# A change to a kernel

A Trainium2 kernel in raw Bass. Each change is traced through the code before it is run; then its result is given, and at the end why.

## The inputs

From the reference program:

~~~python
D_MODEL = 1024
BATCH = 1
SEQ = 256
DEPTH = 2
HEAD_DIM = 64
MIX_WIDTH = D_MODEL
DIFF_WIDTH = MIX_WIDTH // 2
MOBA_WIDTH = MIX_WIDTH - DIFF_WIDTH
DIFF_HEADS = DIFF_WIDTH // (2 * HEAD_DIM)
DIFF_V_DIM = 2 * HEAD_DIM
MOBA_HEADS = MOBA_WIDTH // HEAD_DIM
PROJ_WIDTH = 3 * DIFF_WIDTH + 3 * MOBA_WIDTH
N_BIAS_HEADS = DIFF_HEADS + MOBA_HEADS
D_FF = ((8 * D_MODEL // 3 + 127) // 128) * 128
CONV_WIDTH = 3
DIFF_Q_BLOCK = 128
MOBA_BLOCK = 256
MOBA_TOPK = 3
MOBA_Q_CHUNK = 64
REL_BUCKETS = 32
REL_MAX_EXACT = REL_BUCKETS // 2
REL_MAX_DISTANCE = 1024
NORM_EPS = 1e-6
GRID_W = 64
CTX_LEN = 256
MIX_WIDTH_2 = D_MODEL
A_HEADS = MIX_WIDTH_2 // (2 * HEAD_DIM)
A_WIDTH = A_HEADS * HEAD_DIM
DECAY_LORA = 64
ICLR_LORA = 64
GATE_LORA = 128
B_HEADS = MIX_WIDTH_2 // (2 * HEAD_DIM)
B_KV_HEADS = 2
WINDOW = 128
BLOCK = 128
C_HEADS = MIX_WIDTH_2 // (2 * HEAD_DIM)
NA_KH = 8
NA_KW = 16
NA_QC = 16
NA_KC = 32
D_HEADS = MIX_WIDTH_2 // (2 * HEAD_DIM)
D_KV_HEADS = 2
def setup_inputs(seed=0):
    out = dict(first_inputs(seed))
    for name, value in second_inputs(seed + 1).items():
        if name != "x":
            out[name + "_2"] = value
    return out
def setup_inputs(seed=0):
    import zlib
    import numpy as np
    out = dict(_drawn_inputs(seed))
    spreads = {}
    factors = {'ln_attn_g': 3.881,
     'qk_norm_g': 5.699,
     'diff_subln_g': 6.801,
     'ln_ffn_g': 4.736,
     'conv_b': 4.69,
     'g_post_mix_2': 13.652,
     'g_pre_ff_2': 11.17,
     'g_post_ff_2': 16.459,
     'a_w2_2': 22.273,
     'a_a0_2': 6.065,
     'a_gn_w_2': 24.531,
     'a_gn_b_2': 56.944,
     'b_sink_2': 45.798,
     'c_rpb_2': 10.391,
     'd_q_gain_2': 8.0,
     'd_k_gain_2': 8.0,
     'a_k_k_2': 2.757,
     'a_r_k_2': 4.145}
    for name, (base, spread) in spreads.items():
        noise = np.random.default_rng([zlib.crc32(name.encode()), seed]).standard_normal(out[name].shape)
        drawn = base * np.exp(spread * noise) if base else spread * noise
        out[name] = __import__('jax').numpy.asarray(drawn.astype(out[name].dtype))
    for name, factor in factors.items():
        out[name] = (out[name] * factor).astype(out[name].dtype)
    return out
~~~

## The kernel

This version passes the check below. Parts that the changes do not touch are left out, as marked.

~~~python
import math
from contextlib import ExitStack
import numpy as np
import concourse.bass as bass
from concourse import mybir
F32 = mybir.dt.float32
U8 = mybir.dt.uint8
R32 = mybir.dt.float32r
ALU = mybir.AluOpType
ACT = mybir.ActivationFunctionType
AX_X = mybir.AxisListType.X
P = 128
D = 1024
KT = D // P
SEQ = 256
TT = SEQ // P
DEPTH = 2
HD = 64
# ... lines 19 to 21 left out
FT = D_FF // P
# ... lines 23 to 26 left out
QUARTER = 32
# ... lines 28 to 96 left out
PARAM_GROUPS = [
# ... lines 98 to 107 left out
def first_and_second_block(nc, I, consts, out):
    with ExitStack() as ctx:
# ... lines 110 to 112 left out
        def sem(name):
            if name not in made:
                made[name] = ctx.enter_context(nc.semaphore(name))
            return made[name]
        h_lat = sb("h_lat", [P, TT, D])
        h_ctx = sb("h_ctx", [P, TT, D])
        pcol = sb("pcol", [P, len(PARAM_GROUPS), P])
# ... lines 120 to 125 left out
        bcast = sb("bcast", [P, 10])
# ... lines 127 to 130 left out
        arena = sb("arena", [P, n_arena + (HIGH + RAW) * SLOT])
# ... lines 132 to 144 left out
        ident, head_ones, flip64, ones = const("ident"), const("head_ones"), const("flip64"), const("ones")
# ... lines 146 to 151 left out
        class Region:
            def __init__(self, at=0, slots=0):
                self.at, self.end = at, n_arena + slots * SLOT
            def take(self, *shape):
                n = int(np.prod(shape))
                v = arena[:, self.at:self.at + n]
                self.at += n
                assert self.at <= self.end, self.at
                if len(shape) == 2:
                    v = v.rearrange("p (a b) -> p a b", a=shape[0])
                elif len(shape) == 3:
                    v = v.rearrange("p (a b c) -> p a b c", a=shape[0], b=shape[1])
                elif len(shape) == 4:
                    v = v.rearrange("p (a b c d) -> p a b c d", a=shape[0], b=shape[1], c=shape[2])
                return v
        param_at = {}
        for g, group in enumerate(PARAM_GROUPS):
# ... lines 169 to 180 left out
        def stage(key, acc=0, tr=0, sc=0, val=0, grp=0):
# ... lines 182 to 205 left out
        def wait_drained(eng, pool, f):
            _, _, drained = POOLS[pool]
            eng.wait_ge(drained[f % len(drained)], f // len(drained) + 1)
# ... lines 209 to 214 left out
        def r32(v):
# ... lines 216 to 220 left out
            width = edges[i + 1] - edges[i]
            return bass.AP(tensor=windows[i][:, :].tensor, offset=p0 * width + at - edges[i], ap=[[width, v.ap[0][1]]] + list(v.ap)[1:])
        def plan_tok(key, w, kts, f0, blocks, pieces=None):
# ... lines 224 to 326 left out
        def pairs(ncols):
# ... lines 328 to 432 left out
        qn = r1.take(2, 512)
        sq = r1.take(2, 512)
        at_att = r1.at
        prob = r1.take(2, 2, 512)
        probT = r1.take(2, 1024)
# ... lines 438 to 481 left out
        def norm_pool(pool, key, tts=range(TT)):
# ... lines 483 to 488 left out
        def norm_scale(dve, norm, tt):
# ... lines 490 to 492 left out
            if norm_n[key]:
                before = [k for k in norm_n if norm_n[k] == norm_n[key] - 1][0]
# ... lines 495 to 574 left out
        def tok_gemm(pe, key, f, kts, blocks, lhsT, ready=None, before=None, pieces=None):
            g = chunk_at[key]
            order = pieces or range(0, kts, 4)
            for b, tts in enumerate(blocks):
                for k0 in order:
                    w = parts(pe, g)
                    kn, width = chunks[g].shape[1], chunks[g].shape[2]
                    if ready:
                        ready(k0 + kn)
                    for n, tt in enumerate(tts):
                        if before:
                            before(b, k0, n)
                        ps = claim(pe, "acc", f + n) if k0 == order[0] else bank("acc", f + n)
                        for k in range(kn):
                            ins = mm3(pe, ps[:, 0:width], lhsT(k0 + k, tt), both(w, lambda v: v[:, k, :]),
# ... lines 590 to 596 left out
        def tok_walk(eng, ahead, key, kts, blocks, evacuate=None, last=True):
# ... lines 598 to 622 left out
        def feat_gemm(pe, key, f, n, rhs, start=0):
# ... lines 624 to 628 left out
                    x = rhs(kt)
                    ins = mm3(pe, ps[:, 0:x[0].shape[1]], both(w, lambda v: v[:, kt, (i % 2) * P:(i % 2 + 1) * P]), x,
                              kt == 0, kt == KT - 1)
                ins.then_inc(acc_full, 1)
# ... lines 633 to 647 stand in the diff
                self.sc = [sc_at[key] + u + (u // 2 + 1 if self.ada else 0) for u in range(n)]
                self.base = att_units[0]
                att_units[0] += n
                self.spread_units, self.split_units = featured_units
                featured_units[0] += len(self.featured)
                if self.halves:
                    featured_units[1] += len(self.featured)
                self.sunk = sunk_units[0]
                if sink:
                    sunk_units[0] += n
                self.neg_max, self.total, self.recip = (stats(2 * n) for _ in range(3))
                self.extra = stats(2 * n) if sink else None
                self.mix = stats(n) if neg_lam is not None else None
                self.tr, self.ada_tr, self.more = [], [], []
                f = tr_at[key]
                for u in range(n + 1):
                    if self.ada and u % 2 == 0 and u >= 2:
                        self.ada_tr.append(f)
                        f += 1
                    if u < n:
                        blocks = (1 if diff(u) else 2) * (width(u) // P)
                        self.tr.append(range(f, f + -(-blocks // 4)))
                        f += -(-blocks // 4)
                        if u < extra:
                            self.more.append(f)
                            f += 1
# ... lines 674 to 677 left out
            def values_at(self, u):
                return ("val", val_at[self.key] + u) if self.group is not None else ("sc", self.sc[u])
            def blocks(self, u):
                return [(m, kb) for m in range(1 if self.diff(u) else 2) for kb in range(self.width(u) // P)]
            def scores(self, pe, u):
                for m, f in enumerate(self.banks_of(u)):
                    ps = claim(pe, "acc", f)
                    pe.matmul(ps[:, 0:self.width(u)], self.q(u, m), self.k(u, m), start=True, stop=True).then_inc(acc_full, 1)
            def turn(self, pe, u):
                if u in self.featured:
                    for f in self.banks_of(u):
                        wait_drained(pe, "acc", f)
                else:
                    pe.wait_ge(att_comb, self.base + u + 1)
                b = self.blocks(u)
                for i, f in enumerate(self.tr[u]):
                    ps = claim(pe, "tr", f)
                    for n, (m, kb) in enumerate(b[4 * i:4 * i + 4]):
                        ins = pe.transpose(ps[:, n * P:(n + 1) * P], self.prob[:, u % 2, m, kb * P:(kb + 1) * P], ident)
                    ins.then_inc(tr_full, 1)
            def values(self, pe, u):
# ... lines 699 to 701 left out
                if u in self.featured:
# ... lines 703 to 705 left out
                for n, (m, kb) in enumerate(b):
                    x = self.v(u, m, kb)
                    e = x.shape[1]
                    ins = pe.matmul(ps[:, m * e:(m + 1) * e], self.probT[:, u % 2, n * P:(n + 1) * P], x,
                                    start=(kb == 0), stop=(kb == self.width(u) // P - 1))
                ins.then_inc(POOLS[self.values_at(u)[0]][1], 1)
            def values_by_feature(self, pe, u, ps):
                n = self.width(u) // P
                for kb in range(n):
# ... lines 715 to 724 stand in the diff
                self.scores(pe, 1)
                for u in range(self.n):
                    if self.ada:
                        ada_pe(pe, self, u // 2, u % 2)
                    if self.group is not None and u % 2 == 0:
                        group_pe(pe, self.group, u // 2)
# ... lines 731 to 734 left out
                    if self.ada and u and u % 2 == 0:
# ... lines 736 to 739 left out
                if self.ada:
                    ada_turn(pe, self, len(self.ada) - 1)
                self.values(pe, self.n - 1)
                if self.group is not None:
                    group_turn(pe, self.group, mod_row)
            def maxima(self, dve, u):
                w = self.width(u)
                ps = [filled(dve, "acc", f) for f in self.banks_of(u)]
                if self.bias:
                    for m in range(2):
                        b = self.bias(u, m)
# ... lines 751 to 753 left out
                        h = self.sink(u) + m if self.sink else None
# ... lines 755 to 760 left out
                if self.sink:
                    link(dve, ins)
                    h = self.sink(u)
# ... lines 764 to 766 left out
            def combine(self, dve, u):
                for f in self.banks_of(u):
                    wait_drained(dve, "acc", f)
                total, recip = self.total[:, 2 * u:2 * u + 2], self.recip[:, 2 * u:2 * u + 2]
                if self.sink:
                    dve.wait_ge(att_sunk, 2 * (self.sunk + u) + 2)
                    link(dve, dve.tensor_tensor(total, total, self.extra[:, 2 * u:2 * u + 2], ALU.add))
                ins = dve.reciprocal(recip, total)
                if self.diff(u):
                    link(dve, ins)
                    mix = self.mix[:, u:u + 1]
                    link(dve, dve.scalar_tensor_tensor(mix, total[:, 0:1], recip[:, 1:2], self.neg_lam, ALU.mult, ALU.mult))
                    w = self.width(u)
                    ins = dve.scalar_tensor_tensor(self.prob[:, u % 2, 0, 0:w], self.prob[:, u % 2, 1, 0:w], mix,
                                                   self.prob[:, u % 2, 0, 0:w], ALU.mult, ALU.add)
                ins.then_inc(att_comb, 1)
            def scaled_by_act(self, u):
                return self.group is not None and u < self.n - 2 and u not in self.featured
            def outputs_act(self, act, u):
                f = self.values_at(u)
                ps, y = filled(act, *f), self.y(u)
                for m in range(1 if self.diff(u) else 2):
                    c = slice(0, P) if self.diff(u) else slice(m * HD, (m + 1) * HD)
                    ins = act.activation(y[:, c], ps[:, c], ACT.Copy, scale=self.recip[:, 2 * u + m:2 * u + m + 1])
                ins.then_inc(drain(*f), 1)
            def outputs(self, dve, u):
                f = self.values_at(u)
                ps = filled(dve, *f)
                if self.diff(u):
                    ins = dve.tensor_scalar(self.y(u), ps[:, 0:P], self.recip[:, 2 * u:2 * u + 1], None, ALU.mult)
                else:
                    ins = dve.tensor_tensor(self.y(u).rearrange("p (m e) -> p m e", m=2),
# ... lines 799 to 804 stand in the diff
                ps, spread = filled(dve, *f), self.spread[:, i % n, :]
                if i and n == 1:
                    wait_drained(dve, *self.values_at(u - 1))
                dve.tensor_copy(spread, ps[:, P:2 * P]).then_inc(att_spread, 1)
                if i and self.halves:
                    self.low_by_feature(dve, u - 1)
                dve.wait_ge(att_spread, self.spread_units + i + 1)
                dve.tensor_tensor(self.turned(u)[-1], ps[:, 0:P], spread, ALU.mult).then_inc(drain(*f), 1)
            def high_by_feature(self, act, u):
                wait_drained(act, *self.values_at(u))
                hi, lo = self.turned(u)
                act.activation(r32(hi), lo, ACT.Copy).then_inc(att_high, 1)
            def low_by_feature(self, dve, u):
                hi, lo = self.turned(u)
                dve.wait_ge(att_high, self.split_units + self.featured.index(u) + 1)
                dve.tensor_tensor(r32(lo), lo, r32(hi), ALU.subtract).then_inc(att_low, 1)
            def vector(self, dve, hook=None):
                for u in range(self.n + 2):
# ... lines 823 to 826 left out
                    if u == self.n and self.following is not None:
                        ahead_dve(dve, self.following)
                    if u - 2 in self.featured:
# ... lines 830 to 832 left out
                    if self.ada and u % 2 == 1 and u >= 3:
# ... lines 834 to 838 left out
                if self.group is not None:
                    group_dve(dve, self.group)
            def exps(self, act, u):
                w = self.width(u)
                act.wait_ge(att_max, self.base + u + 1)
                if u >= 2:
                    act.wait_ge(tr_full, self.tr[u - 2][-1] + 1)
                for m, f in enumerate(self.banks_of(u)):
                    act.activation(self.prob[:, u % 2, m, 0:w], bank("acc", f)[:, 0:w], ACT.Exp,
                                   bias=self.neg_max[:, 2 * u + m:2 * u + m + 1], scale=-1.0 if self.bias else 1.0,
                                   accum_out=self.total[:, 2 * u + m:2 * u + m + 1]).then_inc(drain("acc", f), 1)
                if self.sink:
                    for m in range(2):
                        h = self.sink(u) + m
                        act.activation(self.extra[:, 2 * u + m:2 * u + m + 1], bcast[:, 2 + h:3 + h], ACT.Exp,
                                       bias=self.neg_max[:, 2 * u + m:2 * u + m + 1]).then_inc(att_sunk, 1)
# ... lines 855 to 894 left out
        def param_dmas(eng, groups, landed, part=slice(None)):
            eng.wait_ge(params_cleared, 2 if groups[-1] else 1)
            for g in groups:
                for i, (name, n) in list(enumerate(PARAM_GROUPS[g]))[part]:
# ... lines 899 to 902 left out
                    if name in HALF_ROWS:
                        eng.dma_start(prow[r:r + n, g, :].rearrange("n (two c) -> n two c", two=2),
                                      flat.rearrange("(n c) -> n c", c=HD).unsqueeze(1).broadcast_to([n, 2, HD])).then_inc(landed, 16)
# ... lines 906 to 933 left out
        def setup_pe(pe):
            pe.wait_ge(ident_landed, 16)
            pe.wait_ge(params_landed, 16 * len(PARAM_GROUPS[0]))
            pe.transpose(claim(pe, "tr", tr_at["params"])[:, 0:P], prow[:, 0, :], ident).then_inc(tr_full, 1)
        LATER_FILLS = [range(1, 4), range(4, len(PARAM_GROUPS))]
        def later_params_pe(pe):
            pe.wait_ge(later_params_landed, 16 * sum(len(group) for group in PARAM_GROUPS[1:]))
# ... lines 941 to 959 left out
        def setup_dve(dve):
            f = tr_at["params"]
            dve.tensor_copy(pcol[:, 0, :], filled(dve, "tr", f)[:, 0:P]).then_inc(drain("tr", f), 1)
# ... lines 963 to 965 left out
                dve.tensor_copy(pcol[:, groups[0]:groups[-1] + 1, :], filled(dve, "tr", f)[:, 0:n * P].rearrange("p (a b) -> p a b", a=n))\
# ... lines 967 to 982 left out
        def bcast_dve(dve):
            ps = filled(dve, "sc", sc_at["bcast"])
            dve.tensor_copy(bcast[:, :], ps[:, 0:10]).then_inc(bcast_set, 1)
            dve.wait_ge(bcast_set, 1)
            dve.tensor_scalar(neg_sink[:, :], bcast[:, 2:10], -1.0, None, ALU.mult).then_inc(drain("sc", sc_at["bcast"]), 1)
            f = sc_at["t5"]
            dve.tensor_copy(t5_vec[0:N_BIAS, :], filled(dve, "sc", f)[0:N_BIAS, 0:384]).then_inc(drain("sc", f), 1)
        def t5_dve(dve):
            dve.wait_ge(keep_landed, 16)
            dve.tensor_copy(pairs8[:, :, :].rearrange("p a b -> p (a b)"), const("pairs")).then_inc(pairs8_set, 1)
# ... lines 993 to 1007 left out
        def ada_pe(pe, att, i, n):
# ... lines 1009 to 1015 left out
            for k in range(4):
                rows = slice(k * QUARTER, (k + 1) * QUARTER)
                ins = pe.matmul(ps[rows, :], silu_c[:, 4 * n + k, :], w[:, k, :], start=(n == 0), stop=(n == 1),
                                tile_position=(0, k * QUARTER))
# ... lines 1020 to 1024 left out
        def ada_turn(pe, att, i):
            wait_drained(pe, "sc", att.ada_fill(i))
# ... lines 1027 to 1030 left out
        def ada_dve(dve, att, i):
            l, c = att.ada[i] // N_ADA, att.ada[i] % N_ADA
            ps = filled(dve, "tr", att.ada_tr[i])
            dve.tensor_tensor(mod[:, l, 4 * c:4 * c + 4, :], ps[:, 0:8].rearrange("p (a b) -> p a b", a=4),
                              col("b_ada_2", 6 * KT * l + 4 * c, 4).unsqueeze(2).broadcast_to([P, 4, 2]), ALU.add)\
               .then_inc(drain("tr", att.ada_tr[i]), 1)
# ... lines 1037 to 1050 left out
        def group_pe(pe, g, k):
# ... lines 1052 to 1057 left out
            for q in range(4):
                rows = slice(q * QUARTER, (q + 1) * QUARTER)
                ins = pe.matmul(ps[rows, :], silu_c[:, k, :], row_slots[i][:, q * 512:(q + 1) * 512], start=(k == 0), stop=(k == KT - 1),
                                tile_position=(0, q * QUARTER))
# ... lines 1062 to 1065 left out
        def group_turn(pe, g, row):
            wait_drained(pe, "grp", grp_at[("group", g)])
# ... lines 1068 to 1156 left out
        def qkv_dve(dve, l):
            g = chunk_at[("qkv", l)]
            for cb in range(6):
                ahead_dve(dve, g + 2 * cb + HIGH)
                if cb in QK:
# ... lines 1162 to 1167 left out
                    for tt in range(TT):
# ... lines 1169 to 1174 left out
                        dve.tensor_tensor(qn[:, tt, :].rearrange("p (h e) -> p h e", e=HD),
                                          bank("acc", f)[:, :].rearrange("p (h e) -> p h e", e=HD),
                                          qk_rs[:, c:c + 8].unsqueeze(2).broadcast_to([P, 8, HD]), ALU.mult).then_inc(drain("acc", f), 1)
# ... lines 1178 to 1184 left out
        def att1(l):
# ... lines 1186 to 1188 left out
            def bias(u, m):
# ... lines 1190 to 1194 left out
                return vv[:, 0, kb, p * P:(p + 1) * P] if p < 4 else vv[:, 1, kb, (2 * (p - 4) + m) * HD:(2 * (p - 4) + m + 1) * HD]
            def features(u):
                return tuple(v[:, u // 2, (u % 2) * P:(u % 2 + 1) * P] for v in yT1) if u >= 8 else None
            return Attention(("att1", l), 16,
# ... lines 1199 to 1205 stand in the diff
        sub_summed, sub_mean, sub_rstd, sub_scaled = sem("sub_summed"), sem("sub_mean"), sem("sub_rstd"), sem("sub_scaled")
        def subnorm_act(act, l, att):
            def hook(u):
                if 9 <= u <= 12:
                    for n in (2 * (u - 9), 2 * (u - 9) + 1):
                        wait_drained(act, *att.values_at(n))
# ... lines 1212 to 1216 left out
        def subnorm_dve(dve, l, att):
            def hook(u):
# ... lines 1219 to 1221 left out
                if u == 15:
                    dve.wait_ge(sub_rstd, l + 1)
                    for n in (6, 7):
                        wait_drained(dve, *att.values_at(n))
                    rs = sub_rs[:, :].rearrange("p (h t) -> p t h", t=TT)
                    for qt in range(TT):
                        y = y1[:, qt, 0:512].rearrange("p (h e) -> p h e", e=P)
                        dve.tensor_tensor(y, y, rs[:, qt, :].unsqueeze(2).broadcast_to([P, 4, P]), ALU.mult).then_inc(sub_scaled, 1)
# ... lines 1230 to 1235 stand in the diff
        def yT1_pe(pe, l):
            def hook(u):
                if u == 15:
                    pe.wait_ge(sub_scaled, TT * (l + 1))
                    for g in range(2):
                        f = tr_at[("yT1", l)] + g
                        ps = claim(pe, "tr", f)
                        for i in range(2):
                            for tt in range(TT):
                                kt = 2 * g + i
                                ins = pe.transpose(ps[:, i * SEQ + tt * P:i * SEQ + (tt + 1) * P], y1[:, tt, kt * P:(kt + 1) * P], ident)
# ... lines 1247 to 1261 left out
                dve.scalar_tensor_tensor(r32(lo), ps[:, :], sub_gain[:, l:l + 1], r32(hi), ALU.mult, ALU.subtract).then_inc(drain("tr", f), 1)
        def out1_pe(pe, l):
            for g in (0, 1):
                wait_drained(pe, "tr", tr_at[("yT1", l)] + g)
            tok_gemm(pe, ("out1", l), acc_at[("out1", l)], KT, [LAT] * 2,
                     lambda kt, tt: both(yT1, lambda v: v[:, kt, tt * P:(tt + 1) * P]),
                     lambda n: pe.wait_ge(att_low, att[("att1", l)].split_units + 2 * n - 8))
        def add_dve(dve, key, kts, after=None):
# ... lines 1270 to 1305 left out
        def up1_act(act, l):
            for i in range(FT + 2):
# ... lines 1308 to 1310 left out
                if i < FT:
# ... lines 1312 to 1314 left out
                    for s in range(2):
                        act.activation(conv[:, i % 2, s, :], ps[:, s * SEQ:(s + 1) * SEQ], ACT.Identity,
                                       bias=col("conv_b", l * 2 * FT + s * FT + i), scale=conv_col(l, 2, i, s)).then_inc(conv_scaled, 1)
# ... lines 1318 to 1358 left out
        r2 = Region(at1)
        uT = r2.take(KT, S2), r2.take(KT, S2)
        yT = uT
# ... lines 1362 to 1371 left out
        gate_cols = r2.take(P)
        r0 = Region(0)
        rate1 = r0.take(4, S2)
        lc0 = r0.take(4, S2)
        at_lora = r0.at
        lora = r0.take(2, 512)
        assert r0.at <= at1
        q_lat = Region(at_lora).take(2, 512)
# ... lines 1380 to 1385 stand in the diff
            return q_lat[:, tt - TT, :] if tt >= TT else yB[:, tt, :]
        rr, kf, vf = pA[:, 0:4, :], pA[:, 4:8, :], pA[:, 8:12, :]
        r3 = Region(n_arena, slots=HIGH)
        kk = r3.take(4, S2)
        kd = [r3.take(4, S2), kf]
        kka = [rate0, r3.take(4, S2)]
        lc, rates = [lc0, lc1], [rate0, rate1]
        squares, kk_wide = rate0, kka[1]
        v_turned = Region(at_turned).take(NCH, 4, CH)
# ... lines 1395 to 1397 left out
        low, mid, gap, far = Region(0), Region(at_lora), Region(at_gap), Region(n_arena + HIGH * SLOT, slots=HIGH + RAW)
        side = [yT[0][:, 0:4, SEQ + CH * i:SEQ + CH * (i + 1)] for i in range(4)]
# ... lines 1400 to 1418 left out
        y_full = yT[1]
        y_st = y_full[:, 0:4, :].rearrange("p j (c v) -> p j c v", c=NCH)
        r4 = Region(0)
        gate_ff = r4.take(2, D)
        gate_mix0 = lc[1].rearrange("p j t -> p (j t)").rearrange("p (s d) -> p s d", s=2)
        r4 = Region(at2)
        o_mix0 = r4.take(4, D)
        r4 = Region(at2)
# ... lines 1427 to 1429 left out
        r4 = Region(at1)
# ... lines 1431 to 1538 left out
        def dup_heads(ps, n=2):
            return ps.rearrange("p (k e) -> p k e", k=2).unsqueeze(2).broadcast_to([P, 2, n, HD])
        def projB_act(act):
# ... lines 1542 to 1552 left out
            for j in range(4):
                for i, (x, b) in enumerate(((lc, "a_w0_2"), (rates, "a_a0_2"))):
                    for d in range(2):
                        f = lora_fill(i, j, d)
                        act.activation(x[d][:, j, :], filled(act, "tr" if i else "sc", f)[:, :], ACT.Sigmoid, bias=col(b, 4 * d + j))\
# ... lines 1558 to 1568 left out
        def projB_dve(dve):
# ... lines 1570 to 1589 left out
            for j in range(4):
                dve.tensor_scalar(kk[:, j, :], kf[:, j, :], col("a_k_k_2", j), None, ALU.mult).then_inc(kk_done, 1)
# ... lines 1592 to 1594 left out
        def behind_zeros(zeros, bias):
            return bass.AP(tensor=zeros.tensor, offset=zeros.offset, ap=[list(zeros.ap[0]), [bias.offset - zeros.offset, 2], [1, SEQ]])
# ... lines 1597 to 1599 left out
            return u // 4
        def featuresB(c0):
            return lambda u: (yB[:, u // 2, c0 + (u % 2) * P:c0 + (u % 2 + 1) * P],)
        def attBl():
# ... lines 1604 to 1616 stand in the diff
                wait_drained(act, "sc", (att_bl if tt >= TT else att_bc).sc[6 + tt % TT])
                act.activation(r32(yT[0][:, 4:8, tt * P:(tt + 1) * P]), yB[:, :, tt * P:(tt + 1) * P], ACT.Copy).then_inc(yTB_high, 1)
        def yTB_dve(dve, tiles):
            for tt in tiles:
                dve.wait_ge(yTB_high, tt + 1)
                hi, lo = (v[:, 4:8, tt * P:(tt + 1) * P] for v in yT)
# ... lines 1623 to 1635 left out
        kka_done = sem("kka_done")
        HEADS = [slice(0, HD), slice(HD, P)]
        eye64 = const("eye64")
        def decays_dve(dve, d):
# ... lines 1640 to 1642 left out
            link(dve, dve.tensor_tensor(chunked, chunked, l_mid[d].unsqueeze(2).broadcast_to([P, 4 * NCH, CH]), ALU.subtract))
# ... lines 1644 to 1649 left out
        def kd_dve(dve, d, j):
# ... lines 1651 to 1654 left out
            link(dve, dve.scalar_tensor_tensor(t, rates[d][:, j, :], -1.0, kf[:, j, :], ALU.add, ALU.mult))
            dve.scalar_tensor_tensor(kd[d][:, j, :], t, col("a_k_a_2", j), kf[:, j, :], ALU.mult, ALU.add).then_inc(prep_done, 1)
        def under_latent_dve(dve):
            def hook(u):
# ... lines 1659 to 1662 left out
                if u == 8:
                    dve.wait_ge(kk_rn, 1)
                    dve.tensor_copy(kk_wide.rearrange("p j (b e) -> p (j b) e", e=HD), kk_rs[:, :].unsqueeze(2).broadcast_to([P, 32, HD]))                       .then_inc(kk_widened, 1)
            return hook
        def under_context_pe(pe, att):
            def hook(u):
                ps = claim(pe, "tr", att.more[u])
                if u < 4:
                    pe.wait_ge(kk_widened, 1)
                    wide = kk_wide.rearrange("p j t -> p (j t)")
                    for tt in ALL:
                        c = 8 * tt + 2 * u
                        ins = pe.transpose(ps[:, tt * P:(tt + 1) * P], wide[:, c * HD:(c + 2) * HD], ident)
# ... lines 1676 to 1684 left out
        def under_context_act(act, att):
            def hook(u):
                i = u - 5
                if i >= 0:
                    if i == 0:
                        act.wait_ge(prep_done, 8)
                    f = att.more[4 + i]
# ... lines 1692 to 1694 left out
        def under_context_dve(dve, att):
            def hook(u):
                j = u - 1
                if 0 <= j < 4:
                    ps = filled(dve, "tr", att.more[j])
                    if j == 0:
                        dve.wait_ge(kk_done, 4)
                    dve.tensor_tensor(kk[:, j, :], kk[:, j, :], ps[:, :], ALU.mult).then_inc(drain("tr", att.more[j]), 1)
# ... lines 1703 to 1712 stand in the diff
                step_identity(pool, d, 0)
            for q in scans:
                pool.memset(q.y[:, :, :], 0.0).then_inc(y_cleared, 1)
        def prep_act(act):
            act.wait_ge(kka_done, 8)
# ... lines 1718 to 1728 left out
        def rows_of(lev, i):
            at, n = HD - (HD >> lev), HD >> lev + 1
            return pairs8[:, i, at:at + n].unsqueeze(1).unsqueeze(3).broadcast_to([P, 4, n, 1 << lev])
        def nq_fill(s, d, g):
            return acc_at[("step", s)] + 2 * d + g
        def chain_fill(s, d, what):
            return acc_at[("step", s)] + 4 + 2 * "gusy".index(what) + d
# ... lines 1736 to 1738 left out
        def turned_fill(s, d, i):
            return tr_at[("step", s)] + TURNS.index((d, i))
# ... lines 1741 to 1753 left out
        def step_ar(dve, d, s):
# ... lines 1755 to 1758 left out
            dve.scalar_tensor_tensor(q.ar[:, s % 2, :, 0, :], kk[:, :, sl], -1.0, q.l_pe[:, :, 1 - incl:1 - incl + CH], ALU.mult, ALU.mult)
            dve.tensor_tensor(q.ar[:, s % 2, :, 1, :], rr[:, :, sl], q.l_pe[:, :, incl:incl + CH], ALU.mult).then_inc(ar_done[d], 1)
        def step_bk(pool, d, s):
# ... lines 1762 to 1764 left out
            else:
                pool.wait_ge(kka_done, 8)
# ... lines 1767 to 1770 left out
        def step_identity(pool, d, s):
# ... lines 1772 to 1774 left out
            pool.tensor_copy(q.xt[:, :, :], eye64.unsqueeze(1).broadcast_to([P, 4, CH])).then_inc(xt_reset[d], 1)
# ... lines 1776 to 1791 left out
        def step_pe(pe, s):
# ... lines 1793 to 1815 left out
            if s == 1:
                pe.wait_ge(mod_ready, 2 * DEPTH)
                pe.transpose(claim(pe, "tr", tr_at["gates"])[0:mod_gates.shape[1], 0:P], mod_gates, ident).then_inc(tr_full, 1)
# ... lines 1819 to 1881 left out
        def step_act(act, s):
# ... lines 1883 to 1889 left out
            if s == 1:
                n = mod_gates.shape[1]
                act.activation(gate_cols[0:n, :], filled(act, "tr", tr_at["gates"])[0:n, 0:P], ACT.Copy).then_inc(drain("tr", tr_at["gates"]), 1)
# ... lines 1893 to 2078 left out
        def y_high_act(act, hf, jp):
            wait_drained(act, "sc", rwkv_fill(hf, jp, 1))
            act.activation(r32(stream_cols(yT[0], hf, 2 * jp, 2 * jp + 2)), stream_cols(y_full, hf, 2 * jp, 2 * jp + 2), ACT.Copy).then_inc(yA_high, 1)
# ... lines 2082 to 2118 left out
        class Post:
            def __init__(self, key, l, w, streams, o, gate, squares=None, product=None, kts=None):
                self.key, self.l, self.w, self.streams, self.o, self.gate = key, l, w, streams, o, gate
                self.squares, self.product, self.kts = squares, product, kts
                self.split_limit = chunk_at["ff1_1"] if key == "mix1" else len(chunks)
                self.tiles = [(s, (h_ctx if s else h_lat)[:, t, :]) for s in streams for t in range(TT)]
                n = len(self.tiles)
                self.gate_landed = sem("gate_" + key)
                self.f0 = acc_at.get("post_" + key)
                self.ss, self.ms, self.rs = stats(2 * n), stats(n), stats(n)
                self.order = CONTEXT_FIRST if key == "ff0" else [(hf, t) for hf in range(2) for t in range(n)]
                self.rows_before = sum(len(p.streams) for p in posts.values())
                self.tiles_before = sum(len(p.tiles) for p in posts.values())
                posts[key] = self
            def gate_out(self, sp):
                for i, s in enumerate(self.streams):
                    at = 2 * KT * (2 * self.l + self.w)
                    sp.dma_start(gate_rows[self.rows_before + i].rearrange("(k p) -> k p", p=P),
                                 gate_cols[at + s:at + 2 * KT:2, :]).then_inc(gates_stored, 16)
# ... lines 2138 to 2157 left out
            def squared(self, dve, hf, t):
                dve.wait_ge(post_squared, 2 * self.tiles_before + self.order.index((hf, t)) + 1)
# ... lines 2160 to 2290 left out
        def ff0_tensor(pe, post):
            def among(key):
                def place(block, k0, n):
                    if block == 0 and key in NEAR_ROUNDS:
                        near_pe(pe, NEAR_ROUNDS.index(key), n)
# ... lines 2296 to 2311 left out
            for e in range(EIGHTHS + 1):
# ... lines 2313 to 2316 left out
                if e:
                    pe.wait_ge(hid_ready, e * ET)
                    lhsT = lambda kt, tt: both(hid, lambda v: v[:, (e - 1) % 2, kt, tt * P:(tt + 1) * P])
                    if e < EIGHTHS:
                        tok_gemm(pe, ("ff2", e - 1), acc_at[("ff2", e - 1)], ET, [ALL] * 2, lhsT, before=among(("ff2", e - 1)))
                    else:
                        last_round(("ff2", e - 1), lhsT)
        def ff0_scalar(act, post, following):
# ... lines 2325 to 2329 left out
            post.round_squares(act, ("ff2", EIGHTHS - 1), following)
        def ff0_vector(dve, post, following):
            for e in range(EIGHTHS + 1):
                if e < EIGHTHS:
                    hidden_dve(dve, *eighth(e))
                if e:
                    if e < EIGHTHS:
                        post.add_round(dve, ("ff2", e - 1), e == 1)
                    else:
                        post.add_last(dve, ("ff2", e - 1), following)
# ... lines 2340 to 2349 left out
        r5 = Region(0)
# ... lines 2351 to 2355 left out
        r5 = Region(at2)
# ... lines 2357 to 2359 left out
        ckT = r5.take(4, S2)
        dqT = r5.take(4, SEQ)
        dkT = r5.take(2, S2)
        at_y2 = r5.at
# ... lines 2364 to 2369 stand in the diff
        prob2T = r5.take(2, 1024)
        assert r5.at <= at2
        r5 = Region(at_ff0_end)
        hankels = [v.rearrange("p (h k) -> p h k", h=8) for v in (xn.rearrange("p t d -> p (t d)"), r5.take(8 * SEQ))]
        near.append(hankels[1])
        no_near = r5.take(SEQ)
        r5 = Region(at2)
# ... lines 2377 to 2401 left out
        def near_dve(dve, again, n):
            qt, f = 1 - again, sc_at["near"] + 4 * again + n
            win = const("near")[:, qt * SEQ:(qt + 1) * SEQ].unsqueeze(1).broadcast_to([P, 2, SEQ])
# ... lines 2405 to 2464 left out
        def proj1_dve(dve):
# ... lines 2466 to 2479 left out
            for n, (x, f, nh, c, lat) in enumerate(D_UNITS):
                dve.wait_ge(d_rstd, n + 1)
                xh = x.rearrange("p (h e) -> p h e", e=HD)
                link(dve, dve.tensor_tensor(xh, xh, d_rs[:, c:c + nh].unsqueeze(2).broadcast_to([P, nh, HD]), ALU.mult))
                ins = dve.tensor_tensor(xh, xh, gain_row[:, 0 if n < 2 else 1, :].unsqueeze(1).broadcast_to([P, nh, HD]), ALU.mult)
# ... lines 2485 to 2489 left out
            tok_walk(dve, ahead_dve, "proj1_v", KT, 1)
        def features2(kt):
            return lambda u: tuple(v[:, kt + u // 2, (u % 2) * P:(u % 2 + 1) * P] for v in yT2)
        def attC():
# ... lines 2494 to 2506 stand in the diff
        ff0 = Post("ff0", 0, 1, (1, 0), o_ff0, gate_ff, squares=hid[1][:, 0])
        mix1 = Post("mix1", 1, 0, (0,), o_mix1, gate_mix1, product="out2_1", kts=KT)
        ff1 = Post("ff1", 1, 1, (0,), o_ff1, gate_ff, product="ff2_1", kts=FT2)
        def ctx_ready(eng, tt=TT - 1):
# ... lines 2511 to 2568 left out
        def _(sp):
            first_sync_dma(sp)
            for g in range(len(chunks)):
# ... lines 2572 to 2597 left out
                for j in range(*GROUP_LOADS.get(g, (0,))):
                    if j == 16:
                        sp.wait_ge(acc_full, acc_at[("down1", 0)] + 4)
                    if j % 16 == 10:
                        sp.wait_ge(val_full, val_at[("att1", j // 16)] + 16)
# ... lines 2603 to 2609 left out
            sp.wait_ge(out_stored, 16 * TT)
        @block.gpsimd
        def _(pool):
            setup_pool(pool)
# ... lines 2614 to 2625 stand in the diff
            for jp in range(2):
                y_low_pool(pool, 0, jp)
            gn_pool(pool, 1)
            for jp in range(2):
                y_low_pool(pool, 1, jp)
# ... lines 2631 to 2636 stand in the diff
        def _(act):
            param_dmas(act, [0], params_landed, slice(0, 6))
            norm_squares(act, first_norm(0, "attn"))
            ahead_act(act, 0)
# ... lines 2641 to 2644 left out
            for l in range(DEPTH):
# ... lines 2646 to 2650 left out
                att[("att1", l)].scalar(act, subnorm_act(act, l, att[("att1", l)]))
# ... lines 2652 to 2665 left out
            att_bl.scalar(act)
# ... lines 2667 to 2690 left out
        def _(pe):
# ... lines 2692 to 2703 left out
                att[("att1", l)].tensor(pe, yT1_pe(pe, l))
# ... lines 2705 to 2730 left out
            tok_gemm(pe, "out2_1", mix1.f0, KT, [LAT] * 2, mix_lhs(yT2), lambda n: pe.wait_ge(att_low, att_c.split_units + 2 * n))
# ... lines 2732 to 2824 left out
~~~

## The check

Each version is built for the chip and then run in the instruction-level simulator with its race detector on. The run must end, and the outputs must be finite and agree with the reference within bounds. A version can fail by a data race, a semaphore race, a deadlock, NaN or inf, wrong values, a read of memory that it has not written, or a refusal by the build. The simulator fills memory that was never written with NaN and refuses most reads of bytes that still belong to an earlier tile. The race detector takes semaphore waits and drains, with what follows from them, as order. Queue order serves between TensorE's matmuls and transposes, except in the row-tile case below; on another engine it does not order a compute instruction's write after an earlier compute instruction's read, whatever the distance. It also counts as data races, when nothing orders them, two engines on one PSUM bank and 32-partition quadrant, reads included; two matmuls from different row tiles of one tiling mode into one bank and quadrant; and two Pool instructions in which different Q7 cores both read or both write the same 16 partitions, the cores being counted from each operand's start partition. A wait on an engine's compute instruction covers its earlier compute instructions. Most reads of SBUF or PSUM bytes last written under another tensor's name are refused, padding included.

## Change 1, to the kernel above

~~~diff
--- before.py
+++ after.py
@@ -633,15 +633,15 @@
         att_max, att_comb, att_sunk = sem("att_max"), sem("att_comb"), sem("att_sunk")
         att_units = [0]
         sunk_units = [0]
-        att_spread, att_high, att_low = sem("att_spread"), sem("att_high"), sem("att_low")
+        att_spread, att_high, att_low, att_wide = sem("att_spread"), sem("att_high"), sem("att_low"), sem("att_wide")
         featured_units = [0, 0]
         class Attention:
-            def __init__(self, key, n, q, k, width, v, y, prob, probT, bias=None, sink=None, neg_lam=None, diff=lambda u: False, ada=None, following=None, extra=0, group=None, turned=None, spread=None):
+            def __init__(self, key, n, q, k, width, v, y, prob, probT, bias=None, sink=None, neg_lam=None, diff=lambda u: False, ada=None, following=None, extra=0, group=None, turned=None, spread=None, wide=None):
                 self.key, self.n, self.q, self.k, self.width, self.v, self.y = key, n, q, k, width, v, y
                 self.prob, self.probT, self.bias, self.sink, self.neg_lam, self.diff = prob, probT, bias, sink, neg_lam, diff
                 self.following = following
                 self.group = group
-                self.turned, self.spread = turned, spread
+                self.turned, self.spread, self.wide = turned, spread, wide
                 self.featured = [u for u in range(n) if turned and turned(u)]
                 self.halves = bool(self.featured) and len(turned(self.featured[0])) == 2
                 self.ada = list(ada) if ada is not None else []
@@ -715,10 +715,9 @@
                     for m in range(2):
                         pe.matmul(ps[m * HD:(m + 1) * HD, 0:P], self.v(u, m, kb), self.probT[:, u % 2, (m * n + kb) * P:(m * n + kb + 1) * P],
                                   start=(kb == 0), stop=(kb == n - 1), tile_position=(0, m * HD))
-                pe.wait_ge(att_comb, self.base + u + 1)
-                for m in range(2):
-                    ins = pe.matmul(ps[m * HD:(m + 1) * HD, P:2 * P], self.recip[:, 2 * u + m:2 * u + m + 1].broadcast_to([P, HD]), ident,
-                                    start=True, stop=True, tile_position=(0, m * HD))
+                i = self.featured.index(u)
+                pe.wait_ge(att_wide, self.spread_units + i + 1)
+                ins = pe.transpose(ps[:, P:2 * P], self.wide[:, i % 2, :], ident)
                 ins.then_inc(POOLS[self.values_at(u)[0]][1], 1)
             def tensor(self, pe, hook=None):
                 self.scores(pe, 0)
@@ -799,6 +798,15 @@
                                             ps[:, 0:P].rearrange("p (m e) -> p m e", m=2),
                                             self.recip[:, 2 * u:2 * u + 2].unsqueeze(2).broadcast_to([P, 2, HD]), ALU.mult)
                 ins.then_inc(drain(*f), 1)
+            def widen(self, pool, before=None):
+                for i, u in enumerate(self.featured):
+                    if before and u in before:
+                        before[u]()
+                    pool.wait_ge(att_comb, self.base + u + 1)
+                    if i >= 2:
+                        pool.wait_ge(att_spread, self.spread_units + i - 1)
+                    pool.tensor_copy(self.wide[:, i % 2, :].rearrange("p (m e) -> p m e", m=2),
+                                     self.recip[:, 2 * u:2 * u + 2].unsqueeze(2).broadcast_to([P, 2, HD])).then_inc(att_wide, 1)
             def outputs_by_feature(self, dve, u):
                 f = self.values_at(u)
                 n, i = self.spread.shape[1], self.featured.index(u)
@@ -1199,7 +1207,7 @@
                              lambda u, m: qk(0, u)[m * HD:(m + 1) * HD, (u % 2) * P:(u % 2 + 1) * P],
                              lambda u, m: qk(1, u)[m * HD:(m + 1) * HD, 0:(u % 2 + 1) * P],
                              lambda u: (u % 2 + 1) * P, v, lambda u: y1[:, u % 2, (u // 2) * P:(u // 2 + 1) * P],
-                             prob, probT, turned=features, spread=qn[:, :, 0:P], bias=bias, neg_lam=bcast[:, l:l + 1], diff=lambda u: u < 8,
+                             prob, probT, turned=features, spread=qn[:, :, 0:P], wide=qn[:, :, P:2 * P], bias=bias, neg_lam=bcast[:, l:l + 1], diff=lambda u: u < 8,
                              group=2 * l, following=chunk_at[("out1", l)])
         yT1_high = sem("yT1_high")
         sub_ss, sub_ms, sub_rs = stats(8), stats(8), stats(8)
@@ -1230,6 +1238,8 @@
                 if u == 16:
                     yT1_dve(dve, l)
             return hook
+        def pool_att1(pool, l):
+            att[("att1", l)].widen(pool, {13: lambda: subnorm_pool(pool, l)})
         def subnorm_pool(pool, l):
             pool.wait_ge(sub_mean, l + 1)
             pool.tensor_tensor(sub_rs[:, :], sub_ms[:, :], half[:, 0:8], ALU.pow).then_inc(sub_rstd, 1)
@@ -1380,6 +1390,7 @@
         yB, qT = yT[0][:, 0:4, :], yT[0][:, 4:8, :]
         probBT = yT[1][:, 4:8, :].rearrange("p (a b) c -> p a (b c)", a=2)
         kT = yT[1][:, 0:2, :]
+        wideB = yT[1][:, 2, 0:2 * P].rearrange("p (a b) -> p a b", a=2)
         half_way = at2 - 6 * 512 - at_lora
         probB = arena[:, at_lora:at_lora + 2 * half_way].rearrange("p (a r) -> p a r", a=2)[:, :, 0:2 * 512].rearrange("p a (m c) -> p a m c", m=2)
         def q_tok(tt):
@@ -1604,13 +1615,13 @@
             return Attention("attBl", 8, lambda u, m: heads(qT, u, m, slice(SEQ + (u % 2) * P, SEQ + (u % 2 + 1) * P)),
                              lambda u, m: kT[m * HD:(m + 1) * HD, kv_of(u), :], lambda u: S2,
                              lambda u, m, kb: v_tok[:, kb, kv_of(u) * HD:(kv_of(u) + 1) * HD],
-                             None, probB, probBT, turned=featuresB(SEQ), spread=gate_cols.unsqueeze(1),
+                             None, probB, probBT, turned=featuresB(SEQ), spread=gate_cols.unsqueeze(1), wide=wideB,
                              bias=lambda u, m: behind_zeros(const("no_bias"), const("band")[:, (u % 2) * SEQ:(u % 2 + 1) * SEQ]), sink=lambda u: 2 * (u // 2), ada=range(16, 20))
         def attBc():
             return Attention("attBc", 8, lambda u, m: heads(qT, u, m, slice((u % 2) * P, (u % 2 + 1) * P)),
                              lambda u, m: kT[m * HD:(m + 1) * HD, kv_of(u), 0:SEQ], lambda u: SEQ,
                              lambda u, m, kb: v_tok[:, kb, kv_of(u) * HD:(kv_of(u) + 1) * HD],
-                             None, probB, probBT, turned=featuresB(0), spread=gate_cols.unsqueeze(1), sink=lambda u: 2 * (u // 2), ada=range(20, 24), extra=8)
+                             None, probB, probBT, turned=featuresB(0), spread=gate_cols.unsqueeze(1), wide=wideB, sink=lambda u: 2 * (u // 2), ada=range(20, 24), extra=8)
         yTB_high, yTB_low = sem("yTB_high"), sem("yTB_low")
         def yTB_act(act, tiles):
             for tt in tiles:
@@ -1703,10 +1714,14 @@
             return hook
         def prep_pool(pool, att):
             pool.wait_ge(prep_done, 8)
-            for d in range(2):
-                for j in range(4):
-                    wait_drained(pool, "tr", att.more[3 if d else j])
-                    pool.tensor_tensor(kka[d][:, j, :], kk[:, j, :], rates[d][:, j, :], ALU.mult).then_inc(kka_done, 1)
+            def key_rates(*pairs):
+                def place():
+                    for d, j in pairs:
+                        wait_drained(pool, "tr", att.more[3 if d else j])
+                        pool.tensor_tensor(kka[d][:, j, :], kk[:, j, :], rates[d][:, j, :], ALU.mult).then_inc(kka_done, 1)
+                return place
+            att.widen(pool, {1: key_rates((0, 0)), 2: key_rates((0, 1)), 3: key_rates((0, 2)), 4: key_rates((0, 3), (1, 0)),
+                             5: key_rates((1, 1), (1, 2)), 6: key_rates((1, 3))})
             for d in range(2):
                 step_bk(pool, d, 0)
             for d in range(2):
@@ -2364,6 +2379,7 @@
         rope2 = r5.take(2, 512)
         sq2 = r5.take(2, 512)
         spread2 = Region(at_y2).take(2, P)
+        wide2 = Region(at_y2 + 2 * P).take(2, P)
         yT2 = uT1
         r5 = Region(at1 + 2 * KT * SEQ)
         prob2 = r5.take(2, 2, 512)
@@ -2494,13 +2510,13 @@
             return Attention("attC", 8, lambda u, m: heads(cqT, u, m, slice((u % 2) * P, (u % 2 + 1) * P)),
                              lambda u, m: heads(ckT, u, m, slice(0, S2)), lambda u: S2,
                              lambda u, m, kb: cv_tok[:, kb, (2 * (u // 2) + m) * HD:(2 * (u // 2) + m + 1) * HD],
-                             None, prob2, prob2T, turned=features2(0), spread=spread2,
+                             None, prob2, prob2T, turned=features2(0), spread=spread2, wide=wide2,
                              bias=lambda u, m: behind_zeros(no_near, near[u % 2][:, 2 * (u // 2) + m, :]))
         def attD():
             return Attention("attD", 8, lambda u, m: heads(dqT, u, m, slice((u % 2) * P, (u % 2 + 1) * P)),
                              lambda u, m: dkT[m * HD:(m + 1) * HD, kv_of(u), :], lambda u: S2,
                              lambda u, m, kb: dv_tok[:, kb, kv_of(u) * HD:(kv_of(u) + 1) * HD],
-                             None, prob2, prob2T, turned=features2(4), spread=spread2)
+                             None, prob2, prob2T, turned=features2(4), spread=spread2, wide=wide2)
         att = {("att1", l): att1(l) for l in range(DEPTH)}
         att_bl, att_bc, att_c, att_d = attBl(), attBc(), attC(), attD()
         mix0 = Post("mix0", 0, 0, (1, 0), o_mix0, gate_mix0, product="out2_0", kts=KT)
@@ -2614,12 +2630,13 @@
             for l in range(DEPTH):
                 norm_pool(pool, ("attn", l))
                 qkv_pool(pool, l)
-                subnorm_pool(pool, l)
+                pool_att1(pool, l)
                 norm_pool(pool, ("ffn", l))
                 up1_pool(pool, l)
             for key, *_ in mod_norms(0, 0):
                 norm_pool(pool, key)
             kk_pool(pool)
+            att_bl.widen(pool)
             prep_pool(pool, att_bc)
             for s in range(NCH):
                 step_pool(pool, s)
@@ -2631,6 +2648,8 @@
             post_pool(pool, mix0, mod_norms(0, 1))
             post_pool(pool, ff0, mod_norms(1, 0))
             proj1_pool(pool)
+            att_c.widen(pool)
+            att_d.widen(pool)
             post_pool(pool, mix1, mod_norms(1, 1))
             post_pool(pool, ff1, [])
         @block.scalar
~~~

### Trace

1. Hunks in order.
 a. Adds semaphore `att_wide` and a `wide` argument to `Attention`.
 b. `values_by_feature`: two column-tiled matmuls of `recip` against `ident`, with their `att_comb` wait, become a wait on `att_wide` and one `pe.transpose` into `ps[:, P:2 * P]`.
 c. New Pool method `widen`.
 d. att1: `wide=qn[:, :, P:2 * P]`; `pool_att1` calls `subnorm_pool` before unit 13.
 e. `wideB` in `yT[1][:, 2, 0:2 * P]`, for attBl and attBc.
 f. `prep_pool`: the eight `kka` products are spread among attBc's widen units.
 g. `wide2` at `at_y2 + 2 * P`, for attC and attD.
 h. Pool program: `att_bl.widen`, `att_c.widen` and `att_d.widen` are added.

2. Are the values the same? The old matmul gave row m*64+e, column q as the sum over p of recip[p, m] * ident[p, q], which is recip[q, m]. `widen` writes wide[q, m*64+e] = recip[q, m] by `rearrange("p (m e) -> p m e", m=2)` from a [P, 2, 64] broadcast. Its transpose puts recip[q, m] at row m*64+e, column q. That is identical and 128x128, and all of it is fp32.

3. Is the transpose legal beside the accumulation in the same bank? The value matmuls write `ps[..., 0:P]` with `stop=(kb == n - 1)` before it. The Trainium skill says a first matmul clears written bits and not data over its bank and quadrants. Both head groups have finished by then, so their sums stay. All these matmuls contract over 128 rows, so there is one row tile, and TensorE issue order places them. DVE reads only after the single `then_inc` on the transpose, which covers the earlier ones. Pool touches SBUF only: `recip` and `wide`.

4. Counts. `spread_units` is the running total of featured units, taken when the objects are built: att1 layers 0 and 1, then attBl, attBc, attC, attD. Each has 8 featured units (att1's are 8 to 15), so the bases are 0, 8, 16, 24, 32, 40. Pool calls widen in the same order. PE waits for base+1 at i=0, base+5 at i=4 and base+8 at i=7, and Pool has made at least that many increments by then. Pool alone increments `att_wide`, so no other increment can meet a wait.

5. Slot reuse. At i=2 Pool waits `att_spread >= spread_units + 1`, which is the spread copy of unit i=0. DVE makes that copy after `filled(dve, *f)`, hence after PE's transpose of wide slot 0. At i=7 it waits for base+6, which is index 5, the same slot 1. The chain closes both the write after read and the write after Pool's own earlier write.

6. For i=0 and i=1 there is no `att_spread` wait. Is attBc's first write safe against attBl's transposes 6 and 7 of the same `wideB`? Pool waits `att_comb` for attBc unit 0. That `combine` waits for ACT to drain the scores of unit 0, and ACT's drain follows PE's score matmul. With `tensor` run one attention after the other, that matmul is issued after attBl's `self.values(pe, self.n - 1)`, and a wait on it covers the earlier PE work. attC to attD runs the same way; the calls themselves are left out.

7. The removed `att_comb` wait on PE: `turn` for featured units uses `wait_drained` on "acc", so it does not replace it. `att_wide` is incremented only after Pool's `att_comb` wait on the same unit, so PE still learns of the reciprocal. `recip` is a separate `stats(2 * n)` allocation per attention.

8. att1's bytes. `qn` is [P, 2, 512]; spread takes columns 0..127 and wide takes 128..255, so they are disjoint. The earlier users of `qn` are DVE's qkv writes and the reads that consume them. Unit 8's `att_comb` comes from DVE after those writes, through PE scores issued after the qkv transposes. Layer 1's DVE writes to `qn` follow DVE's val waits, each raised after a transpose of `wide`. Both sides of the new access are ordered.

9. Can `subnorm_pool` before unit 13 lock up? Pool waits `sub_mean`. ACT's squares run in its hooks 9 to 12, and those wait for value drains 0 to 7, which are not featured units. DVE meets `sub_rstd` at u == 15. Units 8 to 12 have been widened already, so DVE's outputs through unit 12, at iteration 14, do not need unit 13. Unit 13's output belongs to iteration 15. The line that raises `sub_mean` is left out; it must stand at or before DVE's u == 15 hook. Raised before iteration 15, there is no cycle.

10. `wideB` bytes: `yT` has KT=8 rows of S2=512. kT takes rows 0 and 1, probBT takes rows 4 to 7, and wideB takes half of row 2, so they are disjoint. Row 2 was projection input uT; PE's reads of it precede the scores whose chain leads to `att_comb`. `y_st` covers rows 0 to 3 later, in the scan. Hidden placements between might touch row 2; the printed regions, `side` in yT[0] among them, do not. Pool writes and PE reads both use the arena's name, so an older r32 window's bytes are not read.

11. attBl: Pool reaches `att_bl.widen` after `kk_pool`. If kk_pool waited on a late DVE hook inside attBl there would be a cycle. `squares` is `rate0`, which projB's sigmoid also fills, so the printed aliasing suggests that the squares are consumed in the projection. The hook at u == 8 only consumes `kk_rn`. kk_pool's body is left out.

12. attBc with key_rates. `pool.wait_ge(prep_done, 8)` stands before unit 0. `under_context_dve`'s printed code, which ends at `return hook`, makes no `kd_dve` call visibly, and ACT asks for the same 8 at its u = 5, so the count must be raised by earlier work.
 Trips: before unit 1, (0, 0) needs more[0], which DVE drains at its u=1 hook. Unit 1's output belongs to DVE u=3. Before unit 2, more[1] drains at DVE u=2, and the output is at u=4. Before unit 4, more[3] drains at DVE u=4, and unit 4's output is at u=6. PE fills more[3] in its hook 3, which at most needs earlier values. Each wait looks back, so there is no cycle. Products at units 5 and 6 need only more[3].
 In-place `kka[0] = rate0` follows prep_done. `kka[1] = kk_wide` is written only after more[3], whose PE fill is the last read of kk_wide. All eight products run once: (0, 0..3) and (1, 0..3).

13. `wide2`: `rope2` begins at `at_y2` and is 1024 columns. spread2 takes 0..255 of it and wide2 takes 256..511. The rope data is dead once the projection ends; attC's unit 0 `att_comb` follows DVE's projection work and, through PE's scores, the transposes. att_d follows att_c on Pool. No bound is passed, since `Region` ends at n_arena.

14. Pool neighbours: all copies start at partition 0 over 128 partitions, so each Q7 core keeps to its own 16. `recip` comes from DVE behind a wait.

15. Weighing: no certain fault was found. The riskiest new access is Pool's overwrite of `wide` while PE may still be reading it; `pool.wait_ge(att_spread, self.spread_units + i - 1)` closes it. What remains is a deadlock through the unseen producers for `kk_pool` or `sub_mean`, or a hidden tenant of yT[1] row 2. The forecast is a pass.

Verdict before the run: it passes the check (chance of passing: 80 in 100).

### Result

The version failed with a data race.

~~~text
RaceCondition: Single-core race (core 0)
WRITE(arena) without proper synchronization with prior op WRITE(arena) which is Activation instruction #646, but this WRITE is only synchronized with Activation instructions through #645.
Prior Instruction I-2693 : ACT Activation wait:S[att_max]>=34 out=[dt.float32@arena_set+10240:[[42760, 128], [1, 512]], dt.float32@stat_set+1003:[[1460, 128], [1, 1]]] in=[dt.float32@acc1_set:[[512, 128], [1, 512]], dt.float32@stat_set+987:[[1460, 128], [1, 1]], -1, 0] func=ActivationFunctionType.Exp  update:S[acc_drained1]++1
Current Instruction I-1005 :  PL TensorCopy wait:S[att_comb]>=33 out=[dt.float32@arena_set+10240:[[42760, 128], [1, 128]]] in=[dt.float32@stat_set+1017:[[1460, 128], [1, 2], [0, 64]]]  update:S[att_wide]++1
~~~

## Trying a fix

The prior op is ACT's Exp of attBl unit 1, m=0: `att_max` 34 is base 32 plus 2. The current op is Pool's `widen` of attBl unit 0: `att_comb` 33. Both write arena column 10240. With two 4096-column halves, `yT` runs 5120 to 13312; `wideB` starts at 9216+1024=10240. `probB` slot 1 starts at `at_lora+half_way` = `at2-6*512` = 13312-3072 = 10240, so it owns rows 2 and 3 of `yT[1]`. Step 10 counted `kT` and `probBT` but missed it; change 1's `wideB` line is the fault. Ordering alone would still let one tenant destroy the other: a repair needs other bytes. During attBl the context half of `yB` row 3 looks free until attBc's outputs of units 6 and 7. In attBc, scores are 256 wide, so columns 256 to 511 of `yT[1]` row 3, inside slot 1, are unused.

~~~diff
--- before.py
+++ after.py
@@ -1391,5 +1391,6 @@
         probBT = yT[1][:, 4:8, :].rearrange("p (a b) c -> p a (b c)", a=2)
         kT = yT[1][:, 0:2, :]
-        wideB = yT[1][:, 2, 0:2 * P].rearrange("p (a b) -> p a b", a=2)
+        wide_bl = yT[0][:, 3, 0:2 * P].rearrange("p (a b) -> p a b", a=2)
+        wide_bc = yT[1][:, 3, SEQ:SEQ + 2 * P].rearrange("p (a b) -> p a b", a=2)
         half_way = at2 - 6 * 512 - at_lora
         probB = arena[:, at_lora:at_lora + 2 * half_way].rearrange("p (a r) -> p a r", a=2)[:, :, 0:2 * 512].rearrange("p a (m c) -> p a m c", m=2)
@@ -1616,5 +1617,5 @@
                              lambda u, m: kT[m * HD:(m + 1) * HD, kv_of(u), :], lambda u: S2,
                              lambda u, m, kb: v_tok[:, kb, kv_of(u) * HD:(kv_of(u) + 1) * HD],
-                             None, probB, probBT, turned=featuresB(SEQ), spread=gate_cols.unsqueeze(1), wide=wideB,
+                             None, probB, probBT, turned=featuresB(SEQ), spread=gate_cols.unsqueeze(1), wide=wide_bl,
                              bias=lambda u, m: behind_zeros(const("no_bias"), const("band")[:, (u % 2) * SEQ:(u % 2 + 1) * SEQ]), sink=lambda u: 2 * (u // 2), ada=range(16, 20))
         def attBc():
@@ -1622,5 +1623,5 @@
                              lambda u, m: kT[m * HD:(m + 1) * HD, kv_of(u), 0:SEQ], lambda u: SEQ,
                              lambda u, m, kb: v_tok[:, kb, kv_of(u) * HD:(kv_of(u) + 1) * HD],
-                             None, probB, probBT, turned=featuresB(0), spread=gate_cols.unsqueeze(1), wide=wideB, sink=lambda u: 2 * (u // 2), ada=range(20, 24), extra=8)
+                             None, probB, probBT, turned=featuresB(0), spread=gate_cols.unsqueeze(1), wide=wide_bc, sink=lambda u: 2 * (u // 2), ada=range(20, 24), extra=8)
         yTB_high, yTB_low = sem("yTB_high"), sem("yTB_low")
         def yTB_act(act, tiles):
~~~

attBl writes only `yB` columns 256 to 511, and attBc reaches row 3's context half after attBl's transposes. attBc's Exp fills only columns 0 to 255 of each probability row, and its first `att_comb` follows attBl's last Exp and probability transposes. No count or space total moves. The risks are a hidden tenant of either half row, a later scan write unordered behind the last transpose, and the unseen `prep_done` producers. A pass is likelier than not. Chance of passing: 77 in 100.

The patched version passed the check.

The run confirms that both new places build, order and compute rightly together; neither was tested alone, and the patched version was not run on a chip. The patch cures the fault: each buffer now has bytes of its own while its attention runs, and no wait was added. It gives up no overlap and no part of the change, only the single shared buffer. That no left-out line disturbs either half row while its buffer is live was a guess, which the run bears out. No further place needs mending.

## Why change 1 failed

The deciding rule is the check's: two engines that write the same bytes are a data race when no wait or drain, and nothing that follows from one, orders the two writes. `combine` of a unit waits only for that unit's own exps and sink exps, so the next unit's Exp is free to run beside the `widen` that follows.

Before the change no printed Pool line wrote these columns during attBl. `recip` went from its own statistics columns straight into TensorE, and within attBl the probability slot had ACT as its writer, held behind PE's transposes by the `tr_full` wait in `exps`.

A chip would be harmed, since the Trainium skill says engines run independently and unsynchronized access is a real hazard: unit 1's probabilities or unit 0's reciprocals could be lost.

The trace in hindsight. Step 10 went wrong. It listed "kT takes rows 0 and 1, probBT takes rows 4 to 7" and called `wideB` disjoint, but never placed `probB`, whose definition stands just below `wideB` in the hunk. The definition of `at2` is not printed, but `prob2`, taken at `at1 + 2 * KT * SEQ`, and `assert r5.at <= at2` put it at or past the end of `yT[1]`, enough to ask which rows a slot counted back from it would take.

Step 10 also said that the printed regions do not touch row 2, which is false, since `probB` is printed and does; step 15 repeated "a hidden tenant" as a residual risk. Step 6 ordered Pool only against PE's reads of `wideB` and did not ask which other engine writes those columns during attBl. The patched version uses what such a map shows: attBl and attBc leave different columns free, so each gets its own buffer.

To carry over. When a change carves a new buffer from an arena slice, place every buffer live at that time in absolute columns, including those built by arithmetic back from a region's end, before calling rows free.
